# A change to a kernel

A Trainium2 kernel in Tile. Each change is traced through the code before it is run; then its result is given, and at the end why.

## The inputs

From the reference program:

~~~python
D_MODEL = 1024
BATCH = 1
SEQ = 1024
DEPTH = 2
EPS = 1e-6
MEM_LEN = 256
N_BRANCH = 4
A_WIDTH = 256
A_GROUPS = 4
A_GROUP_DIM = A_WIDTH // A_GROUPS
A_CHUNK = 128
B_HEADS = 8
B_NOPE = 64
B_ROPE = 32
B_QK_DIM = B_NOPE + B_ROPE
B_VDIM = 64
B_Q_RANK = 768
B_KV_RANK = 256
B_WIDTH = B_HEADS * B_VDIM
ATTN_BLOCK = 128
ROPE_THETA = 10000.0
C_WIDTH = 256
C_GROUP = 16
C_GROUPS = C_WIDTH // C_GROUP
C_STATE = 64
M_HEADS = 4
M_HEAD_DIM = 64
M_WIDTH = M_HEADS * M_HEAD_DIM
IN_SIZES = (A_WIDTH, A_WIDTH, A_WIDTH,
            B_Q_RANK, B_KV_RANK, B_ROPE, B_WIDTH,
            C_WIDTH, C_WIDTH,
            M_WIDTH, M_WIDTH,
            N_BRANCH * D_MODEL)
IN_WIDTH = sum(IN_SIZES)
kernel_name = "hybrid_gated_gmlp_mla_s5_memxattn"
~~~

The reference program's inputs, by name, type and shape:

~~~text
x: float32 [1, 1024, 1024]
mem: float32 [1, 256, 1024]
positions: int32 [1, 1024]
norm_g: float32 [2, 1024]
w_in: float32 [2, 1024, 7456]
b_merge: float32 [2, 4096]
a_norm_g: float32 [2, 256]
a_w_s: float32 [2, 4, 128, 128]
a_b_s: float32 [2, 4, 128]
b_q_norm_g: float32 [2, 768]
b_kv_norm_g: float32 [2, 256]
b_w_uq: float32 [2, 768, 768]
b_w_ukv: float32 [2, 256, 1024]
b_qk_g_q: float32 [2, 96]
b_qk_g_k: float32 [2, 96]
c_a_re: float32 [2, 16, 64]
c_a_im: float32 [2, 16, 64]
c_log_dt: float32 [2, 16]
c_b_re: float32 [2, 16, 64, 16]
c_b_im: float32 [2, 16, 64, 16]
c_c_re: float32 [2, 16, 16, 64]
c_c_im: float32 [2, 16, 16, 64]
c_d: float32 [2, 256]
c_w_glu: float32 [2, 256, 256]
c_b_glu: float32 [2, 256]
m_norm_g: float32 [2, 1024]
m_w_kv: float32 [2, 1024, 512]
m_qk_g_q: float32 [2, 64]
m_qk_g_k: float32 [2, 64]
w_br_a: float32 [2, 256, 1024]
w_br_b: float32 [2, 512, 1024]
w_br_c: float32 [2, 256, 1024]
w_br_m: float32 [2, 256, 1024]
w_out: float32 [2, 1024, 1024]
~~~

## The kernel

This version passes the check below. Parts that the changes do not touch are left out, as marked.

~~~python
import math
from contextlib import ExitStack
import concourse.bass as bass
import concourse.tile as tile
from concourse import mybir
from concourse.masks import make_identity
F32 = mybir.dt.float32
F32R = mybir.dt.float32r
BF16 = mybir.dt.bfloat16
I32 = mybir.dt.int32
AF = mybir.ActivationFunctionType
ALU = mybir.AluOpType
AX = mybir.AxisListType
MUL, ADD, SUB = ALU.mult, ALU.add, ALU.subtract
P = 128
D = 1024
S = 1024
EPS = 1e-6
NEG = -1.0e30
TWO_PI = 2.0 * math.pi
C1 = 6.28125
C2 = 1.9350051879882812e-3
C3 = TWO_PI - C1 - C2
MAGIC = 12582912.0
GELU_C = math.sqrt(2.0 / math.pi)
GELU_A = 0.044715
QK_SCALE = 96.0 ** -0.5
M_SCALE = 64.0 ** -0.5
B_CKV, B_CQ, B_CIN, B_BG, B_MG, B_CG, B_AU, B_AG, B_MQ, B_MRG = 0, 2, 8, 10, 14, 16, 18, 20, 22, 24
BR_KT = (2, 4, 2, 2)
BR_OFF = (0, 2, 6, 8)
CONSTS = (("norm_g", 8), ("b_merge", 32), ("gq_norm", 6), ("gkv_norm", 2), ("b_glu", 2), ("gm_norm", 8), ("gmq", 1), ("gmk", 1),
          ("b_s", 4), ("c_d", 16), ("c_a_re", 8), ("c_a_im", 8), ("c_log_dt", 8), ("gq_nope", 1), ("gk_nope", 1),
          ("gq_x1", 1), ("gq_x2", 1), ("gk_rope", 32))
class Trunk:
    def __init__(self, ctx, tc, a, out, depth):
        self.tc, self.nc, self.a, self.out, self.L = tc, tc.nc, a, out, depth
        mk = lambda **k: ctx.enter_context(tc.tile_pool(**k))
        self.cp = mk(name="cp", bufs=1)
        self.up = mk(name="up", bufs=NU)
        self.wp = mk(name="wp", bufs=2)
        self.bp = mk(name="bp", bufs=NBW)
# ... lines 43 to 45 left out
        self.pmm = mk(name="pmm", bufs=2, space=bass.MemoryType.PSUM)
        self.ptr = mk(name="ptr", bufs=2, space=bass.MemoryType.PSUM)
        self.dp = mk(name="dp", bufs=1, space=bass.MemoryType.DRAM)
        self.nid = 0
    def _n(self, base):
        self.nid += 1
        return f"{base}_{self.nid}"
    def U(self, base="u", dt=F32):
        n = self._n(base)
        UNAMES.add(n)
        return self.up.tile([P, 1024], dt, tag="u", name=n)
    def C(self, shape, base, dt=F32):
        n = self._n(base)
        return self.cp.tile(shape, dt, tag=n, name=n)
    def ss(self, n, base="s"):
        assert n <= 64
        t = self.sp.tile([P, 64], F32, tag="ss", name=self._n(base))
        return t[:, :n]
    def mm(self):
        return self.pmm.tile([P, 1024], F32, tag="mm", name=self._n("mm"))
    def tr(self):
        return self.ptr.tile([P, 512], F32, tag="tr", name=self._n("tr"))
    def pv(self):
        return self.ppv.tile([P, 512], F32, tag="pv", name=self._n("pv")) if self.ppv else self.tr()
    def psum(self, ctx, first):
        mk = lambda n, b: ctx.enter_context(self.tc.tile_pool(name=n, bufs=b, space=bass.MemoryType.PSUM))
        self.pbg = mk("pbg", 2 if first else 1)
        self.ppv = None if first else mk("ppv", 1)
    def tt(self, out, x, y, op, eng=None):
        (eng or self.nc.vector).tensor_tensor(out=out, in0=x, in1=y, op=op)
    def ts(self, out, x, s1, op0, s2=None, op1=None, eng=None):
        kw = {} if op1 is None else {"op1": op1}
        (eng or self.nc.vector).tensor_scalar(out=out, in0=x, scalar1=s1, scalar2=s2, op0=op0, **kw)
    def stt(self, out, x, s, y, op0, op1):
        self.nc.vector.scalar_tensor_tensor(out=out, in0=x, scalar=s, in1=y, op0=op0, op1=op1)
    def act(self, out, x, f, **k):
        self.nc.scalar.activation(out, x, f, **k)
    def split(self, hi, lo, src, gain=None, sub_eng=None):
        if gain is None:
            self.act(hi, src, AF.Copy)
            self.tt(lo, src, hi.bitcast(F32), SUB, eng=sub_eng)
        elif isinstance(gain, float):
            self.act(hi, src, AF.Copy, scale=gain)
            self.stt(lo, src, gain, hi.bitcast(F32), MUL, SUB)
        else:
            self.act(hi, src, AF.Identity, scale=gain)
            self.stt(lo, src, gain, hi.bitcast(F32), MUL, SUB)
    def rsqrt(self, x, n):
        y, h, t = self.ss(n, "ry"), self.ss(n, "rh"), self.ss(n, "rt")
        self.ts(y.bitcast(I32), x.bitcast(I32), 1, ALU.arith_shift_right)
        self.ts(y.bitcast(I32), y.bitcast(I32), -1, MUL, 0x5F3759DF, ADD)
        self.ts(h, x, -0.5, MUL)
        for _ in range(3):
            self.tt(t, y, y, MUL)
            self.tt(t, t, h, MUL)
            self.stt(y, t, 1.5, y, ADD, MUL)
        return y
    def sincos(self, sin, cos, x, n, tmp):
        k, r, b = tmp
        self.ts(k, x, 1.0 / TWO_PI, MUL, MAGIC, ADD)
        self.ts(k, k, MAGIC, SUB)
        self.stt(r, k, -C1, x, MUL, ADD)
        self.stt(r, k, -C2, r, MUL, ADD)
        self.stt(r, k, -C3, r, MUL, ADD)
        self.ts(r, r, math.pi, ALU.min, -math.pi, ALU.max)
        self.act(sin, r, AF.Sin)
        self.stt(b, r, -1.0, r, MUL, ALU.max)
        self.act(cos, b, AF.Sin, scale=-1.0, bias=self.half_pi)
    def wsplit(self, ap, n, gains=None, keep=False, bg=False, raw=None, eng=None):
        raw = (self.wraw(bg) if raw is None else raw)[:, :n]
        self.nc.sync.dma_start(out=raw, in_=ap)
        hi, lo = (self.U("wkh", F32R), self.U("wkl", F32R)) if keep else self.wpair(bg)
        if gains is None:
            self.nc.vector.tensor_copy(hi[:, :n], raw)
            self.tt(lo[:, :n], raw, hi[:, :n].bitcast(F32), SUB, eng=eng or self.nc.gpsimd)
        else:
            m = n // len(gains)
            for k, g in enumerate(gains):
                sl = slice(k * m, (k + 1) * m)
                self.split(hi[:, sl], lo[:, sl], raw[:, sl], gain=g)
        return hi, lo
    def wraw(self, bg=False):
        if bg:
            return self.bp.tile([P, 1024], F32, tag="br", bufs=1, name=self._n("br"))
        return self.wp.tile([P, 1024], F32, tag="wr", name=self._n("wr"))
    def wpair(self, bg=False):
        pool, x = (self.bp, "b") if bg else (self.wp, "w")
        return [pool.tile([P, 1024], F32R, tag=x + t, name=self._n(x + t)) for t in "hl"]
    def mmr(self, out, lhsT, rhs, start, stop):
        self.nc.tensor.matmul(out, lhsT, rhs, start=start, stop=stop)
    def block(self, w, xs, nkt):
        ps = self.mm()
        self.block_into(ps, w, 0, xs, nkt)
        return ps
    def block_into(self, ps, w, woff, xs, nkt, kts=None):
        hi, lo = w
        for kt in kts or range(nkt):
            sl = slice(woff + kt * P, woff + (kt + 1) * P)
            xh, xl = xs[kt]
            for j, (wa, xa) in enumerate(((hi, xh), (hi, xl), (lo, xh))):
                for h in range(2):
                    self.mmr(ps[:, h * 512:(h + 1) * 512], wa[:, sl], xa[:, h * 512:(h + 1) * 512],
                             kt == 0 and j == 0, kt == nkt - 1 and j == 2)
    def half_block(self, ps, w, xs, hs):
        hi, lo = w
        for kt in range(8):
            sl = slice(kt * P, (kt + 1) * P)
            xh, xl = xs[kt]
            self.mmr(ps, hi[:, sl], xh[:, hs], kt == 0, False)
            self.mmr(ps, hi[:, sl], xl[:, hs], False, False)
            self.mmr(ps, lo[:, sl], xh[:, hs], False, kt == 7)
    def cm(self, l, bi, xs):
        return self.block(self.wsplit(self.a["w_cm"][l, bi], 1024), xs, 8)
    def load_consts(self):
        a, L = self.a, self.L
        n = a["consts"].shape[1]
        pk = self.C([P, n], "consts")
        self.nc.sync.dma_start(out=pk, in_=a["consts"])
        at = 0
        for name, w in CONSTS:
            setattr(self, name, pk[:, at:at + w * L])
            at += w * L
        self.invf = pk[:, at:at + 16]
        self.invf_col = pk[:, at + 16:at + 17]
    def setup(self):
        nc, a, L = self.nc, self.a, self.L
        C = self.C
        self.ident = C([P, P], "ident")
        make_identity(nc, self.ident)
        self.identb = C([P, P], "identb", BF16)
        make_identity(nc, self.identb)
        self.ones = C([P, 1], "ones")
        nc.vector.memset(self.ones, 1.0)
        self.onesr = C([P, P], "onesr", F32R)
        nc.vector.tensor_copy(self.onesr, self.ones.to_broadcast([P, P]))
        self.zerob = C([P, P], "zerob", BF16)
        nc.gpsimd.memset(self.zerob, 0.0)
        self.maskb = C([P, P], "maskb", BF16)
        nc.gpsimd.memset(self.maskb, 0.0)
        nc.gpsimd.affine_select(out=self.maskb, in_=self.maskb, pattern=[[-1, P]], compare_op=ALU.is_ge,
                                fill=NEG, base=0, channel_multiplier=1)
        self.half_pi = C([P, 1], "hpi")
        nc.gpsimd.memset(self.half_pi, math.pi / 2)
        self.sel2, self.sel8 = C([P, 2], "sel2"), C([P, 8], "sel8")
        for sel, n, w in ((self.sel2, 2, 64), (self.sel8, 8, 16)):
            nc.gpsimd.memset(sel, 1.0)
            nc.gpsimd.affine_select(out=sel, in_=sel, pattern=[[-w, n]], compare_op=ALU.is_ge, fill=0.0,
                                    base=0, channel_multiplier=1)
            nc.gpsimd.affine_select(out=sel, in_=sel, pattern=[[w, n]], compare_op=ALU.is_ge, fill=0.0,
                                    base=w - 1, channel_multiplier=-1)
        self.cscr = self.dp.tile([256, 8, P], F32, name="cscr")
        self.yscr = self.dp.tile([256, 8, P], F32, name="yscr")
        self.gscr = self.dp.tile([2, P, S], F32, name="gscr")
        self.qscr = self.dp.tile([2, P, S], F32, name="qscr")
        self.xscr = self.dp.tile([8, P, S], F32, name="xscr")
        self.kscr = self.dp.tile([8, 96, S], F32, name="kscr")
        self.vscr = self.dp.tile([8, P, 8, 64], F32, name="vscr")
        self.q2scr = self.dp.tile([8, 96, S], F32, name="q2scr")
        self.rkscr = self.dp.tile([64, P], F32, name="rkscr")
        self.tabscr = self.dp.tile([2, P, S], F32, name="tabscr")
        self.ybscr = self.dp.tile([4, P, S], F32, name="ybscr")
        self.bgscr = self.dp.tile([len(BG), P, S], F32, name="bgscr")
        self.ysscr = self.dp.tile([8, P, S], F32, name="ysscr")
        self.riscr = self.dp.tile([6, 16, P], F32, name="riscr")
        self.ymscr = self.dp.tile([2, P, S], F32, name="ymscr")
    def setup_tables(self):
        nc, a, L = self.nc, self.a, self.L
        C = self.C
        shift = self.U("shift").rearrange("p (k j) -> p k j", k=8)
        nc.gpsimd.memset(shift, 0.0)
        idv = self.ident.rearrange("p (c s) -> p c s", c=16)
        for k in range(8):
            nc.vector.tensor_copy(shift[:, k].rearrange("p (c s) -> p c s", c=16)[:, :, 0:8 - k], idv[:, :, k:8])
        self.shscr = self.dp.tile([P, S], F32, name="shscr")
        nc.sync.dma_start(out=self.shscr, in_=shift.rearrange("p k j -> p (k j)"))
        self.bm_half, self.bg_half = C([P, 32 * L], "bmh"), C([P, 2 * L], "bgh")
        self.ts(self.bm_half, self.b_merge, 0.5, MUL)
        self.ts(self.bg_half, self.b_glu, 0.5, MUL)
        self.gqk = C([P, L], "gqk")
        self.tt(self.gqk, self.gq_nope, self.gk_nope, MUL)
# ... lines 226 to 230 left out
        av = ang[:, 0:128].rearrange("p (t f) -> p t f", t=8)
        self.tt(av, posf.unsqueeze(2).to_broadcast([P, 8, 16]), invf.unsqueeze(1).to_broadcast([P, 8, 16]), MUL)
        self.cos, self.sin = C([P, P], "cos"), C([P, P], "sin")
        self.sincos(self.sin, self.cos, ang[:, 0:128], 128,
                    [ang[:, 128 * (i + 1):128 * (i + 2)] for i in range(3)])
        n = 8 * L
        are, aim, ldt = self.c_a_re, self.c_a_im, self.c_log_dt
# ... lines 238 to 254 left out
        for m in (1, 2, 4):
            q = [t4[:, i * 256:i * 256 + m * n].rearrange("p (k n) -> p k n", k=m) for i in range(4)]
            xr, xi = pr[:, 1:m + 1, :], pi[:, 1:m + 1, :]
            br = pr[:, m, :].unsqueeze(1).to_broadcast([P, m, n])
            bi = pi[:, m, :].unsqueeze(1).to_broadcast([P, m, n])
            self.tt(q[0], xr, br, MUL)
            self.tt(q[1], xi, bi, MUL)
# ... lines 262 to 267 left out
        for k in range(3):
# ... lines 269 to 273 left out
            self.tt(xo, p0, p1, SUB)
            self.ts(yo, p2, 2.0, MUL)
            x, y = xo, yo
        self.fr, self.fi = C([P, n], "fr"), C([P, n], "fi")
        nr, den, p0, p1 = v[18:22]
        self.ts(nr, pr[:, 1, :], -1.0, ADD)
        ni = pi[:, 1, :]
        self.tt(p0, are, are, MUL)
# ... lines 282 to 292 left out
    def make_xg(self, l, c, xt):
        hi, lo = self.U(f"xh{c}", F32R), self.U(f"xl{c}", F32R)
        self.split(hi, lo, xt, gain=self.norm_g[:, l * 8 + c:l * 8 + c + 1])
# ... lines 296 to 306 left out
        self.xg.append((hi, lo))
    def tok_sums(self, acc, nt=8):
        ps = self.pv()
        for t in range(nt):
            self.nc.tensor.matmul(ps[:, t:t + 1], acc[:, t * P:(t + 1) * P], self.ones, start=True, stop=True)
        return ps[:, :nt]
    def inv_rms(self, sums, n, width, pre=None):
        m = self.ss(n, "ms")
        if pre is None:
            self.ts(m, sums, 1.0 / width, MUL, EPS, ADD)
            return self.rsqrt(m, n)
        q = self.ss(n, "q")
        self.tt(q, pre, pre, MUL)
        self.tt(m, sums, q, MUL)
        self.ts(m, m, 1.0 / width, MUL, EPS, ADD)
        r = self.rsqrt(m, n)
        self.tt(r, r, pre, MUL)
        return r
    def keep(self, src, n, base):
        t = self.lp.tile([P, n], F32, tag=base, name=self._n(base))
        self.nc.vector.tensor_copy(t, src)
        return t
    def x_stats(self):
        self.rs = self.keep(self.inv_rms(self.tok_sums(self.xacc), 8, D), 8, "rs")
    def x_rows(self):
        hi, lo = self.U("dgh", F32R), self.U("dgl", F32R)
        v = lambda x: x.rearrange("p (t j) -> p t j", t=8)
        wide = lambda x: x.unsqueeze(2).to_broadcast([P, 8, P])
        ident = self.ident.unsqueeze(1).to_broadcast([P, 8, P])
# ... lines 336 to 354 left out
        v3 = lambda i: sb[:, i * 128:(i + 1) * 128].rearrange("p (a c) -> p a c", a=8)
# ... lines 356 to 364 left out
        up = [sd[:, i * 64:(i + 1) * 64].rearrange("p (a s) -> p a s", a=8) for i in range(4)]
# ... lines 366 to 377 left out
    def s5_tables(self, l, q):
        nc = self.nc
        bbr, bbi, Cr, Ci, up, cbr, cbi, gs = self.s5v
# ... lines 381 to 384 left out
        t0, t1 = hv(self.U("st"))
# ... lines 386 to 413 left out
        G = gs[:, q * 128:(q + 1) * 128]
# ... lines 415 to 454 left out
    def s5_input(self, l):
        w = self.wcin if l == 0 else [self.wsplit(self.a["w_cm"][l, B_CIN + b], 1024) for b in range(2)]
        ps = [self.mm() for _ in range(2)]
        for kt in range(8):
            for b in range(2):
                self.block_into(ps[b], w[b], 0, self.xg, 8, (kt,))
        res = []
        for b in range(2):
            cr = self.U("cr")
            self.act(cr, ps[b], AF.Copy)
            res.append(cr)
        return res
    def s5_spread(self, cin):
        for b, cr in enumerate(cin):
            ct = self.U("ct")
            self.tt(ct.rearrange("p (s j) -> p j s", s=8), cr.rearrange("p (j s) -> p j s", s=8),
                    self.rsb.rearrange("p (j s) -> p j s", s=8), MUL)
            self.nc.sync.dma_start(out=self.cscr[b * P:(b + 1) * P].rearrange("c s j -> c (s j)"), in_=ct)
# ... lines 473 to 568 left out
        pv = ps.rearrange("p (t w) -> p t w", t=2)
        sq = self.U("ksq")
        sqv = sq[:, 0:512].rearrange("p (t w) -> p t w", t=2)
        self.act(sqv, pv[:, :, 0:256], AF.Square)
        ssk = self.ss(8, "ssk")
        nc.vector.reduce_sum(out=ssk.rearrange("p (t h) -> p t h", t=2),
                             in_=sqv.rearrange("p t (h d) -> p t h d", h=4), axis=AX.X)
        pre = self.ss(8, "pre")
        nc.vector.tensor_copy(pre.rearrange("p (t h) -> p t h", t=2), rsm.unsqueeze(2).to_broadcast([P, 2, 4]))
        rk = self.inv_rms(ssk, 8, 64, pre)
# ... lines 579 to 601 left out
    def mq_stage(self, l):
        nc = self.nc
        ssm, sqs = self.ss(32, "ssm"), []
# ... lines 605 to 614 left out
        pre = self.ss(32, "pre")
        nc.vector.tensor_copy(pre.rearrange("p (t h) -> p t h", t=8), self.rs.unsqueeze(2).to_broadcast([P, 8, 4]))
        r = self.inv_rms(ssm, 32, 64, pre)
        self.mqs = self.lp.tile([P, 32], F32, tag="mqs", name=self._n("mqs"))
        self.ts(self.mqs, r, M_SCALE, MUL)
    def krope(self, l):
# ... lines 621 to 626 left out
        self.tt(w[:, :, 1], raw, w[:, :, 0].bitcast(F32), SUB)
        ps = self.mm()
        for kt in range(8):
            xh, xl = self.xg[kt]
# ... lines 631 to 638 left out
        self.tt(kc[0:64, :], ps[0:64, :], self.rsb[0:64, :], MUL)
        pt = self.tr()
        for t in range(8):
            nc.tensor.transpose(pt[:, t * 64:(t + 1) * 64], kc[0:64, t * P:(t + 1) * P], self.ident[0:64, 0:64])
        v = [kr[:, i * 256:(i + 1) * 256] for i in range(4)]
        krv, k2, m1, m2 = [x.rearrange("p (t f) -> p t f", t=8) for x in v]
        ptv = pt.rearrange("p (t n f) -> p t n f", t=8, n=2)
        self.act(krv, ptv[:, :, 0], AF.Copy)
        self.tt(krv, ptv[:, :, 1], krv, ADD)
        self.tt(k2, krv, krv, MUL)
        self.sspe = self.lp.tile([P, 8], F32, tag="sspe", name=self._n("sspe"))
        nc.vector.reduce_sum(out=self.sspe, in_=k2, axis=AX.X)
        self.krot = self.lp.tile([P, 8, 32], F32, tag="krot", name=self._n("krot"))
# ... lines 652 to 656 left out
    def rope_key_tables(self, l):
        rt = self.U("rt")[:, 0:512].rearrange("p (n t a f) -> p n t a f", n=2, t=8, a=2)
        g = self.gk_rope[:, l * 32:(l + 1) * 32]
        res = []
        for k, tab in enumerate((self.cos, self.sin)):
            for h in range(2):
                self.tt(rt[:, k, :, h, :], tab.rearrange("p (t f) -> p t f", t=8),
                        g[:, h * 16:h * 16 + 16].unsqueeze(1).to_broadcast([P, 8, 16]), MUL)
            res.append(rt[:, k].rearrange("p t a f -> p t (a f)"))
        return res
    def rope_query_setup(self):
        nc = self.nc
        c, s = self.U("ropec"), self.U("ropes")
        pos, x = self.U("pos", I32), self.U("ang")
        nc.sync.dma_start(out=pos, in_=self.a["pos_b"])
        nc.vector.tensor_copy(x, pos)
        self.ts(x, x, self.invf_col, MUL)
        self.sincos(s, c, x, S, [self.U("rk"), self.U("rr"), self.U("rb")])
        for k, t in enumerate((c, s)):
            nc.sync.dma_start(out=self.tabscr[k], in_=t)
    def rope_query_tables(self):
        res = []
        for k in range(2):
            t = self.U("ropet")
            self.nc.sync.dma_start(out=t, in_=self.tabscr[k])
            res.append(t)
        return res
    def latents(self, l, first, n, base, gain, between=()):
        res = []
        for b in range(n):
            ps = self.cm(l, first + b, self.xg)
            if b < len(between):
                for f in between[b]:
                    f()
                self.mark(f"{base}{l}")
            hi, lo = self.U(f"{base}h{b}", F32R), self.U(f"{base}l{b}", F32R)
            if b == 0:
                acc = self.U(base + "acc")
                self.act(acc, ps, AF.Square)
            else:
                sq = self.U(base + "sq")
                self.act(sq, ps, AF.Square)
                self.tt(acc, acc, sq, ADD, eng=self.nc.gpsimd)
            self.split(hi, lo, ps, gain=gain[:, l * n + b:l * n + b + 1])
            res.append((hi, lo))
        return res, acc
    def head_sums(self, sq, sel, n):
        ps = self.pv()
        for t in range(8):
            self.nc.tensor.matmul(ps[:, t * n:(t + 1) * n], sq[:, t * P:(t + 1) * P], sel, start=True, stop=True)
        return ps[:, 0:8 * n].rearrange("p (t h) -> p t h", t=8)
    def q_stage(self, l, qacc):
        nc = self.nc
        c, s = self.rope_query_tables()
        w = lambda b: self.wsplit(self.a["b_w_uq"][l, b], 768)
        g = [t[:, l:l + 1] for t in (self.gq_x1, self.gq_x2)]
        dst = self.q2scr
        ps1 = self.block(w(0), self.cq, 6)
        ps2 = self.block(w(1), self.cq, 6)
        o1, t1, o2, t2 = [self.U("qr") for _ in range(4)]
        self.stt(o1, ps1, g[0], c, MUL, MUL)
        self.stt(t2, ps1, g[0], s, MUL, MUL)
        self.stt(t1, ps2, g[1], s, MUL, MUL)
        self.stt(o2, ps2, g[1], c, MUL, MUL)
        self.tt(o1, o1, t1, SUB, eng=nc.gpsimd)
        self.tt(o2, o2, t2, ADD, eng=nc.gpsimd)
        sq1, sq2 = self.U("qsq"), self.U("qsq")
        self.act(sq1, ps1, AF.Square)
        self.act(sq2, ps2, AF.Square)
        self.tt(sq1, sq1, sq2, ADD)
        for x, o in enumerate((o1, o2)):
            nc.sync.dma_start(out=dst[:, 64 + 16 * x:80 + 16 * x], in_=o)
        ssr = self.lp.tile([P, 64], F32, tag="ss64", name=self._n("ssr"))
        self.qs = []
        def scales(p, sq):
            if p < 0:
                self.alq = self.keep(self.inv_rms(self.tok_sums(qacc), 8, 768, self.rs), 8, "alq")
                nc.vector.tensor_copy(ssr.rearrange("p (h t) -> p t h", h=8), self.head_sums(sq1, self.sel8, 8))
                return
            ssq = self.ss(16, "ssq")
            sv = ssq.rearrange("p (h t) -> p t h", h=2)
            self.tt(sv, self.head_sums(sq, self.sel2, 2),
                    ssr.rearrange("p (h t) -> p t h", h=8)[:, :, 2 * p:2 * p + 2], ADD)
            pre = self.ss(16, "pre")
            nc.vector.tensor_copy(pre.rearrange("p (h t) -> p h t", h=2), self.alq.unsqueeze(1).to_broadcast([P, 2, 8]))
            r = self.inv_rms(ssq, 16, 96, pre)
            qs = self.lp.tile([P, 16], F32, tag=f"qs{p}", name=self._n("qs"))
            self.ts(qs, r, QK_SCALE, MUL)
            self.qs.append(qs)
        last = (-1, None)
        for p in range(4):
            ps = self.block(w(2 + p), self.cq, 6)
            sq = self.U("qsq")
            self.act(sq, ps, AF.Square)
            q = self.U("q")
            self.ts(q, ps, self.gqk[:, l:l + 1], MUL)
            nc.sync.dma_start(out=dst[2 * p:2 * p + 2, 0:64], in_=q)
            scales(*last)
            last = (p, sq)
        scales(*last)
    def v_stage(self, l):
        nc = self.nc
        wh, wl = self.wsplit(self.a["b_w_v"][l], 1024)
        for t in range(8):
            ps = self.tr()
            xsl = slice(t * P, (t + 1) * P)
            for kt in range(2):
                wsl = slice(kt * 512, (kt + 1) * 512)
                xh, xl = self.ckv[kt]
                self.mmr(ps, xh[:, xsl], wh[:, wsl], kt == 0, False)
                self.mmr(ps, xl[:, xsl], wh[:, wsl], False, False)
                self.mmr(ps, xh[:, xsl], wl[:, wsl], False, kt == 1)
            vt = self.U("vt")
            self.ts(vt[:, 0:512], ps, self.bkv[:, t:t + 1], MUL)
            nc.sync.dma_start(out=self.vscr[:, :, t, :].rearrange("h p d -> p h d"), in_=vt[:, 0:512].rearrange("p (h d) -> p h d", h=8))
    def k_stage(self, l, between):
        nc = self.nc
        w = self.wsplit(self.a["b_w_k"][l], 1024)
        kraw, sqs = [], []
        ssk = self.lp.tile([P, 64], F32, tag="ss64", name=self._n("ssk"))
        def sums(p):
            nc.vector.tensor_copy(ssk[:, p * 16:(p + 1) * 16].rearrange("p (h t) -> p t h", h=2),
                                  self.head_sums(sqs[p], self.sel2, 2))
        for p in range(4):
            ps = self.mm()
            self.block_into(ps, w, p * 256, self.ckv, 2)
            sq = self.U("ksq")
            self.act(sq, ps, AF.Square)
            sqs.append(sq)
            kr = self.U("kraw")
            self.act(kr, ps, AF.Copy)
            kraw.append(kr)
            if p:
                sums(p - 1)
        between()
        sums(3)
        v3 = lambda x: x.rearrange("p (h t) -> p h t", h=8)
        b8 = self.bkv.unsqueeze(1).to_broadcast([P, 8, 8])
        bb = self.ss(64, "bb")
        self.tt(v3(bb), b8, b8, MUL)
        self.tt(ssk, ssk, bb, MUL)
        self.tt(v3(ssk), v3(ssk), self.sspe.unsqueeze(1).to_broadcast([P, 8, 8]), ADD)
        self.ts(ssk, ssk, 1.0 / 96.0, MUL, EPS, ADD)
        rk = self.keep(self.rsqrt(ssk, 64), 64, "rk")
        fk = self.ss(64, "fk")
        self.tt(v3(fk), v3(rk), b8, MUL)
        pt = self.tr()
        nc.tensor.transpose(pt[0:64, 0:P], fk, self.ident)
        fr = self.U("fkr")[0:64, 0:P]
        nc.vector.tensor_copy(fr, pt[0:64, 0:P])
        nc.sync.dma_start(out=self.rkscr, in_=fr)
        rows = self.rkscr.rearrange("(h t) j -> h (t j)", h=8)
        rbs = []
        for p in range(4):
            rb = self.U("rkb")
            nc.sync.dma_start(out=rb, in_=rows[2 * p:2 * p + 2, :].unsqueeze(1).to_broadcast([2, 64, S]))
            rbs.append(rb)
        for x in range(2):
            kro = self.U("kro")
            self.tt(kro.rearrange("p (t h f) -> p t h f", t=8, h=8),
                    self.krot[:, :, x * 16:x * 16 + 16].unsqueeze(2).to_broadcast([P, 8, 8, 16]),
                    rk.rearrange("p (h t) -> p t h", h=8).unsqueeze(3).to_broadcast([P, 8, 8, 16]), MUL, eng=nc.gpsimd)
            kt = self.U("krt")
            for tg in range(2):
                pt = self.tr()
                for j in range(4):
                    t = 4 * tg + j
                    nc.tensor.transpose(pt[:, j * P:(j + 1) * P], kro[:, t * P:(t + 1) * P], self.ident)
                self.act(kt[:, tg * 512:(tg + 1) * 512], pt, AF.Copy)
            nc.sync.dma_start(out=self.kscr[:, 64 + 16 * x:80 + 16 * x], in_=kt)
        for p in range(4):
            self.tt(kraw[p], kraw[p], rbs[p], MUL)
            nc.sync.dma_start(out=self.kscr[2 * p:2 * p + 2, 0:64], in_=kraw[p])
    def fetch(self, src, pair=None, raw=None, sub_eng=None):
        n = src.shape[0]
        raw = self.wraw() if raw is None else raw
        self.nc.sync.dma_start(out=raw[0:n], in_=src)
        hi, lo = pair or (self.U("fh", F32R), self.U("fl", F32R))
        self.split(hi[0:n], lo[0:n], raw[0:n], sub_eng=sub_eng or self.nc.gpsimd)
        return hi, lo
    def load_head(self, h):
        k = self.fetch(self.kscr[h])
        raw, v = self.wraw(), self.U("v", F32R)
        raw = raw[:, 0:512]
        self.nc.sync.dma_start(out=raw, in_=self.vscr[h].rearrange("p t d -> p (t d)"))
        vv = v.rearrange("p (t k d) -> p k t d", t=8, k=2)
        self.split(vv[:, 0], vv[:, 1], raw.rearrange("p (t d) -> p t d", t=8), sub_eng=self.nc.gpsimd)
        return k, v
    def load_q(self, h):
        return self.fetch(self.q2scr[h], self.wpair())
    def attn_scores(self, head, b, qt, kT):
        nc = self.nc
        kh, kl = kT
        qs, hq = self.qs[head // 2], head % 2
        res = []
        for j in range(2):
            t = 2 * b + j
            n = (t + 1) * P
            qh, ql = [x[0:96, t * P:(t + 1) * P] for x in qt]
            ps = self.mm()
            for c0 in range(0, n, 512):
                w = max(min(512, n - c0), 256)
                o = ps[:, c0:c0 + w]
                last = c0 + 512 >= n
                self.mmr(o, qh, kh[0:96, c0:c0 + w], True, False)
                self.mmr(o, qh, kl[0:96, c0:c0 + w], False, False)
                self.mmr(o, ql, kh[0:96, c0:c0 + w], False, not last)
            self.mmr(ps[:, n - P:n], self.identb, self.maskb, False, True)
            mx, nm = self.ss(1, "mx"), self.ss(1, "nm")
            sc = qs[:, hq * 8 + t:hq * 8 + t + 1]
            nc.vector.reduce_max(out=mx, in_=ps[:, 0:n], axis=AX.X)
            self.stt(nm, mx, -1.0, sc, MUL, MUL)
            res.append((ps, n, nm, sc, self.asum[:, hq * 8 + t:hq * 8 + t + 1]))
        return res
    def attn_probs(self, scores):
        pts = []
        for ps, n, nm, sc, sm in scores:
            pr = self.U("pr")
            self.act(pr[:, 0:n], ps[:, 0:n], AF.Exp, bias=nm, scale=sc, accum_out=sm)
            pts.append(pr)
        return pts
    def sum_rows(self, sums, dst):
        nc = self.nc
        ri = self.ss(16, "ri")
        nc.vector.reciprocal(out=ri, in_=sums)
        pt = self.tr()
        nc.tensor.transpose(pt[0:16, 0:P], ri, self.ident)
        rows = self.U("rows")
        nc.vector.tensor_copy(rows[0:16, 0:P], pt[0:16, 0:P])
        nc.sync.dma_start(out=dst, in_=rows[0:16, 0:P])
    def attn_values(self, hh, b, pts, v, y, mid):
        nc = self.nc
# ... lines 889 to 904 left out
        def add(s2, pu):
            for sj in range(2):
                st = 2 * s2 + sj
                vs = v[:, st * P:(st + 1) * P]
                ph, pl = pu[:, sj * 256:sj * 256 + 256], pu[:, 512 + sj * 256:512 + sj * 256 + 256]
                self.mmr(o, vs, ph, st == 0, False)
                self.mmr(o, vs, pl, False, st == 2 * b + 1)
# ... lines 912 to 922 left out
    def fold(self, y, o, hh):
        a, b = slice(hh * 64, hh * 64 + 64), slice(64 - hh * 64, 128 - hh * 64)
        for i in range(0, y.shape[1], 256):
            tmp = self.yp.tile([P, 256], F32, tag="yt", name=self._n("yt"))
            self.act(tmp[a], o[b, i:i + 256], AF.Copy)
            self.tt(y[a, i:i + 256], o[a, i:i + 256], tmp[a], ADD)
    def mem_q(self, head):
        nc = self.nc
        raw, q = self.wraw(), self.U("mq", F32R)
        hs = slice(head % 2 * 64, head % 2 * 64 + 64)
        nc.sync.dma_start(out=raw, in_=self.qscr[head // 2, hs].unsqueeze(0).to_broadcast([2, 64, S]))
        self.act(q, raw, AF.Copy)
        self.tt(q[64:128], raw[64:128], q[64:128].bitcast(F32), SUB)
        return q
# ... lines 937 to 951 left out
    def mem_probs(self, scores, sm):
        ps, nm, sc = scores
        pr = self.U("mpr")
        for j in range(4):
            self.act(pr[:, j * 256:(j + 1) * 256], ps[:, j * 256:(j + 1) * 256], AF.Exp,
                     bias=nm[:, j:j + 1], scale=sc[:, j:j + 1], accum_out=sm[:, j:j + 1])
        return pr
    def mem_values(self, head, c, pr, y):
        nc = self.nc
        pus = []
        for mt in range(2):
            pt = self.tr()
            for j in range(4):
                nc.tensor.transpose(pt[:, j * P:(j + 1) * P], pr[:, j * 256 + mt * P:j * 256 + (mt + 1) * P], self.ident)
            pu = self.U("pT", F32R)
            self.split(pu[:, 0:512], pu[:, 512:1024], pt)
            pus.append(pu)
        o = self.pv()
        for mt in range(2):
            vs = self.mv[:, mt, head]
# ... lines 972 to 974 left out
    def mem_attention(self, l):
        steps = [(h, c) for h in range(4) for c in range(2)]
        qts = {}
        msum = self.lp.tile([P, 64], F32, tag="ss64", name=self._n("msum"))
        sums = [msum[:, 16 * p:16 * p + 16] for p in range(2)]
        def front(i):
            h, c = steps[i]
            at = h % 2 * 8 + 4 * c
            return self.mem_probs(self.mem_scores(h, c, qts[h]), sums[h // 2][:, at:at + 4])
        self.mark(f"mem{l}")
        qts[0] = self.mem_q(0)
        pr = front(0)
        for i, (h, c) in enumerate(steps):
            self.mark(f"mem{l}")
            if c == 0 and h < 3:
                qts[h + 1] = self.mem_q(h + 1)
            nxt = front(i + 1) if i + 1 < len(steps) else None
            if h % 2 == 0 and c == 0:
                y = self.U("ym")
            self.mem_values(h, c, pr, y)
            if h % 2 == 1 and c == 1:
                self.nc.sync.dma_start(out=self.ymscr[h // 2], in_=y)
                self.sum_rows(sums[h // 2], self.riscr[4 + h // 2])
            pr = nxt
            yield
    def attention(self, l):
        steps = [(h, b) for h in range(8) for b in range(4)]
        kv, qts, ys = {}, {}, {}
        sums = self.lp.tile([P, 64], F32, tag="ss64", name=self._n("asum"))
        def load(i):
            if i >= len(steps):
                return
            h, b = steps[i]
            if b == 0:
                qts[h] = self.load_q(h)
                kv[h] = self.load_head(h)
        def scores(i):
            h, b = steps[i]
            self.asum = sums[:, h // 2 * 16:h // 2 * 16 + 16]
            self.mark(f"scores{l}")
            return self.attn_scores(h, b, qts[h], kv[h][0])
        for i in range(3):
            load(i)
        pr = self.attn_probs(scores(0))
        for i, (h, b) in enumerate(steps):
            load(i + 3)
            nxt = scores(i + 1) if i + 1 < len(steps) else None
            if h not in ys:
                ys[h] = ys[h + 1] = self.U("yb")
            box = []
            def mid():
                if nxt is not None:
                    self.mark(f"probs{l}")
                    box.append(self.attn_probs(nxt))
                    self.mark(f"values{l}")
            self.mark(f"values{l}")
            self.attn_values(h % 2, b, pr, kv[h][1], ys[h], mid)
            if h % 2 == 1 and b == 3:
                self.nc.sync.dma_start(out=self.ybscr[h // 2], in_=ys[h])
                self.sum_rows(sums[:, h // 2 * 16:h // 2 * 16 + 16], self.riscr[h // 2])
                self.bg_gate(l, 1, h // 2)
            pr = box[0] if box else None
    def cmn(self, l, bi):
        t = self.U("cmn")
        self.tt(t, self.cm(l, bi, self.xg), self.rsb, MUL)
        return t
    def background(self, l, bi, bias=None, y=None, ri=None, dst=None):
        nc = self.nc
        ft = lambda n, dt=F32: self.fp.tile([P, S], dt, tag="ft", name=self._n(n))
        low = lambda: self.tc.high_priority(offset=-LOW)
        with self.tc.high_priority(offset=-600):
            hi, lo = self.wsplit(self.a["w_cm"][l, bi], 1024, bg=True)
        x = ft("bgx")
        for h in range(2):
            hs = slice(h * 512, (h + 1) * 512)
            with low():
                ps = self.pbg.tile([P, 512], F32, tag="bg", name=self._n("bg"))
                self.half_block(ps, (hi, lo), self.xg, hs)
            self.tt(x[:, hs], ps, self.rsb[:, hs], MUL)
        with low():
            if y is None:
                self.act(x, x, AF.Tanh, scale=0.5, bias=bias)
                nc.sync.dma_start(out=dst, in_=x)
                return
            sg = ft("bgs")
            self.act(sg, x, AF.Tanh, scale=0.5)
            self.stt(x, sg, 1.0, x, ADD, MUL)
            yt = ft("bgy")
            nc.sync.dma_start(out=yt, in_=y)
            if bi in (B_CG, B_CG + 1):
                xv = x.rearrange("p (j s) -> p j s", s=8)
                self.stt(xv, xv, 0.125, yt.rearrange("p (s j) -> p j s", s=8), MUL, MUL)
            else:
                self.stt(x, x, 0.5, yt, MUL, MUL)
                rb = ft("bgr")
                nc.sync.dma_start(out=rb, in_=ri.rearrange("(h t) j -> h (t j)", h=2).unsqueeze(1).to_broadcast([2, 64, S]))
                self.tt(x, x, rb, MUL)
            nc.sync.dma_start(out=dst, in_=x)
    def bg_gate(self, l, br, b):
        bi = {1: B_BG, 2: B_CG, 3: B_MG}[br] + b
        y = {1: self.ybscr, 2: self.gscr, 3: self.ymscr}[br][b]
        self.mark(f"bgnd{l}")
        ri = {1: 0, 2: 0, 3: 4}[br] + b
        self.background(l, bi, y=y, ri=self.riscr[ri], dst=self.ysscr[BR_OFF[br] - 2 + b])
    def bg_merge(self, l, i, c):
        at = l * 32 + 8 * i + c
        self.mark(f"bgnd{l}")
        self.background(l, B_MRG + 8 * i + c, bias=self.bm_half[:, at:at + 1], dst=self.bgscr[BG.index((i, c))])
    def gated(self, br, own):
        ys = []
        for b in range(BR_KT[br]):
            pair = None
            if b < min(own, 2):
                pair = self.wpair(True)
            elif b < own:
                pair = [self.fp.tile([P, S], F32R, tag="ft", name=self._n("ys")) if 2 * b + k < 7 else self.U("ys", F32R)
                        for k in range(2)]
            ys.append(self.fetch(self.ysscr[BR_OFF[br] - 2 + b], pair, self.wraw(True), self.nc.vector))
        return ys
    def silu2(self, l, bi):
        x = self.cmn(l, bi)
        sg = self.U("sg")
        self.act(sg, x, AF.Tanh, scale=0.5)
        self.stt(sg, sg, 1.0, x, ADD, MUL)
        return sg
    def gelu2(self, out, x, tmp):
        self.act(tmp, x, AF.Square)
        self.ts(tmp, tmp, GELU_A, MUL, 1.0, ADD)
        self.tt(tmp, tmp, x, MUL)
        self.act(tmp, tmp, AF.Tanh, scale=GELU_C)
        self.stt(out, tmp, 1.0, x, ADD, MUL)
    def branch_a(self, l):
        nc = self.nc
        w = [self.wsplit(self.a["w_av"][l][:, c * 1024:(c + 1) * 1024], 1024, keep=True, eng=nc.vector) for c in range(2)]
        ga = self.U("ga")[:, 0:256]
        nc.sync.dma_start(out=ga, in_=self.a["a_norm_g"][l])
        vh = [self.U("avh", F32R) for _ in range(2)]
        vl = [self.U("avl", F32R) for _ in range(2)]
        for tg in range(2):
            ps = self.mm()
            for j in range(4):
                t = 4 * tg + j
# ... lines 1117 to 1126 left out
            self.tt(v.rearrange("p (t c) -> p t c", t=4), ps.rearrange("p (t c) -> p t c", t=4),
                    self.rs[:, 4 * tg:4 * tg + 4].unsqueeze(2).to_broadcast([P, 4, 256]), MUL)
            self.gelu2(v, v, tmp)
            self.act(tmp, v, AF.Square, scale=0.5)
            s4 = self.ss(4, "avs")
            nc.vector.reduce_sum(out=s4, in_=tmp.rearrange("p (t c) -> p t c", t=4), axis=AX.X)
            r = self.inv_rms(s4, 4, 256)
# ... lines 1134 to 1180 left out
        return ya
    def merge(self, l, i, ys, first=False, last=False, ahead=None):
        nc = self.nc
        kt = BR_KT[i]
# ... lines 1185 to 1190 left out
        def weights(c):
            off = (BR_OFF[i] * 8 + c * kt) * P
            return self.wsplit(self.a["w_br"][l][:, off:off + 1024], 1024, keep=True, raw=self.wraw(last),
                               eng=nc.vector if first and c == 0 else None)
        nxt = weights(0)
        for c in range(8):
            if ahead and ahead[0] == c:
                res = ahead[1]()
            if c % per == 0:
                wbr = nxt
            if c % per == per - 2 and c < 6:
                nxt = weights(c + 2)
            if (i, c) in BG:
                g = self.U("gate")
                nc.sync.dma_start(out=g, in_=self.bgscr[BG.index((i, c))])
            else:
                g = self.cmn(l, B_MRG + 8 * i + c)
                self.act(g, g, AF.Tanh, scale=0.5, bias=self.bm_half[:, l * 32 + 8 * i + c:l * 32 + 8 * i + c + 1])
            psy = self.mm()
            self.block_into(psy, wbr, (c % per) * kt * P, ys, kt)
            if first:
                m = self.U(f"merged{c}")
                self.stt(m, g, 1.0, psy, ADD, MUL)
                self.mg.append(m)
            else:
                self.stt(g, g, 1.0, psy, ADD, MUL)
                self.tt(self.mg[c], self.mg[c], g, ADD, eng=None if last else nc.gpsimd)
            if last:
                hi, lo = self.U(f"mh{c}", F32R), self.U(f"ml{c}", F32R)
                self.split(hi, lo, self.mg[c], gain=0.5)
                self.mgs.append((hi, lo))
        return res
    def mark(self, n):
        MARKS.append((self.nid + 1, n))
    def run(self):
        nc, a = self.nc, self.a
        warm = self.ss(1, "warm")
        nc.vector.memset(warm, 0.0)
        self.act(warm, warm, AF.Tanh)
# ... lines 1230 to 1233 left out
        for c in range(8):
            nc.sync.dma_start(out=xs[c], in_=a["xT"][c])
            if c == 0:
                self.wcin.append(self.wsplit(a["w_cm"][0, B_CIN + 1], 1024))
        for c in range(8):
            self.make_xg(0, c, xs[c])
        self.mark("setup")
        self.setup()
        for l in range(self.L):
            part = ExitStack()
            self.psum(part, True)
            src = a["xT"] if l == 0 else self.xscr
            dst = self.out if l == self.L - 1 else self.xscr
# ... lines 1247 to 1253 left out
            self.mark(f"ckv{l}")
            self.ckv, kacc = self.latents(l, B_CKV, 2, "kv", self.gkv_norm, ((self.x_rows, lambda: self.s5_spread(cin)),))
            for i, c in BG[:NB1]:
                self.bg_merge(l, i, c)
# ... lines 1258 to 1260 left out
            self.mark(f"mq{l}")
            self.krope(l)
            self.mq_stage(l)
            self.bkv = self.keep(self.inv_rms(self.tok_sums(kacc), 8, 256, self.rs), 8, "bkv")
            def scan(q):
                self.mark(f"s5scan{l}")
                self.s5_scan(l, q, st[q])
            def glu():
                self.mark(f"glu{l}")
                self.s5_glu(l)
            scan(0)
            self.mark(f"s5tab{l}")
            st[1] = self.s5_tables(l, 1)
            self.mark(f"k{l}")
            self.k_stage(l, lambda: self.v_stage(l))
            scan(1)
            self.mark(f"memkv{l}")
            self.mem_kv(l)
            glu()
            if l == 0:
                self.mark("setup")
                self.rope_query_setup()
            for b in range(2):
                self.bg_gate(l, 2, b)
            for _ in self.mem_attention(l):
                pass
            for b in range(2):
                self.bg_gate(l, 3, b)
            for i, c in BG[NB1:NB2]:
                self.bg_merge(l, i, c)
            self.mark(f"cq{l}")
            self.cq, qacc = self.latents(l, B_CQ, 6, "cq", self.gq_norm)
            self.mark(f"qproj{l}")
            self.q_stage(l, qacc)
            part.close()
            part = ExitStack()
            self.psum(part, False)
            for i, c in BG[NB2:]:
                self.bg_merge(l, i, c)
            self.attention(l)
            self.mark(f"brA{l}")
            ysa = self.branch_a(l)
            self.mark(f"mergeA{l}")
            ys = self.merge(l, 0, ysa, first=True, ahead=(AH[0], lambda: self.gated(2, 2)))
            self.mark(f"mergeC{l}")
            ys = self.merge(l, 2, ys, ahead=(AH[1], lambda: self.gated(3, 0)))
            self.mark(f"mergeM{l}")
            ys = self.merge(l, 3, ys, ahead=(AH[2], lambda: self.gated(1, 4)))
            self.mark(f"mergeB{l}")
            self.merge(l, 1, ys, last=True)
            self.mark(f"out{l}")
            for c in range(8):
                xr = self.U("xres")
                nc.sync.dma_start(out=xr, in_=src[c])
                w = self.wsplit(a["w_out"][l, c], 1024)
                if l == self.L - 1 and c == 7:
                    for h in range(2):
                        hs = slice(h * 512, (h + 1) * 512)
                        ps = self.tr()
                        self.half_block(ps, w, self.mgs, hs)
                        self.tt(xr[:, hs], xr[:, hs], ps, ADD)
# ... lines 1322 to 1326 left out
                if l < self.L - 1:
                    self.make_xg(l + 1, c, xr)
            part.close()
NU = 35
AH = (6, 4, 3)
NBW = 2
LOW = 100000
BG = [(1, c) for c in range(8)] + [(3, c) for c in range(6, 8)]
NB1 = 9
NB2 = 10
MARKS = []
UNAMES = set()
def trunk_kernel(tc, a, out, depth=2):
    with ExitStack() as ctx:
        t = Trunk(ctx, tc, a, out, depth)
        t.lp = ctx.enter_context(tc.tile_pool(name="lp", bufs=1))
        t.run()
def _layout(i):
    import numpy as np
    f = {k: np.asarray(v) for k, v in i.items()}
    L = f["w_in"].shape[0]
    A = np.ascontiguousarray
# ... lines 1349 to 1355 left out
    r["inv_freq"] = np.concatenate([np.broadcast_to(freq, (P, half)), np.tile(freq, 8)[:, None]], axis=1)
    r["pos_b"] = A(np.broadcast_to(f["positions"], (P, S)))
    def pcol(v, n):
        return A(v.reshape(L, n, P).transpose(2, 0, 1).reshape(P, L * n))
# ... lines 1360 to 1365 left out
    r["gmq"] = A(np.tile(f["m_qk_g_q"].T, (2, 1)))
    r["gmk"] = A(np.tile(f["m_qk_g_k"].T, (2, 1)))
    r["b_s"] = A(f["a_b_s"].transpose(2, 0, 1).reshape(P, L * 4))
    r["c_d"] = A(np.repeat(f["c_d"].reshape(L, 16, 16).transpose(2, 0, 1).reshape(16, L * 16), 8, axis=0))
    r["gq_nope"] = np.tile(f["b_qk_g_q"][:, :64].T, (2, 1))
    r["gk_nope"] = np.tile(f["b_qk_g_k"][:, :64].T, (2, 1))
    r["gq_x1"] = np.tile(f["b_qk_g_q"][:, 64:80].T, (8, 1))
    r["gq_x2"] = np.tile(f["b_qk_g_q"][:, 80:96].T, (8, 1))
    r["gk_rope"] = np.broadcast_to(f["b_qk_g_k"][:, 64:].reshape(1, L * 32), (P, L * 32))
    def st(v):
        return A(v.reshape(L, 8, 2, 64).transpose(2, 3, 0, 1).reshape(P, L * 8))
    r["c_a_re"] = st(f["c_a_re"])
    r["c_a_im"] = st(f["c_a_im"])
    r["c_log_dt"] = st(np.broadcast_to(f["c_log_dt"][:, :, None], (L, 16, 64)))
    r["consts"] = A(np.concatenate([r.pop(n) for n, _ in CONSTS] + [r.pop("inv_freq")], axis=1))
    def stb(v):
        return v.reshape(L, 8, 2, 64, 16).transpose(0, 2, 3, 1, 4).reshape(L, P, 128)
# ... lines 1383 to 1386 left out
    at = 0
# ... lines 1388 to 1391 left out
    def kmaj(v, kt):
        return A(v.reshape(L, kt, P, -1).transpose(0, 2, 1, 3).reshape(L, P, -1))
    def blocks(v, kt, n):
        return A(v.reshape(L, kt, P, -1, n).transpose(0, 3, 2, 1, 4).reshape(L, -1, P, kt * n))
# ... lines 1396 to 1412 left out
    br = []
# ... lines 1414 to 1418 left out
def kernel(**inputs):
# ... lines 1420 to 1425 left out
    for name, v in arrs.items():
        arrays[f"in_{name}_dram"] = v
        aps[name] = nc.dram_tensor(f"in_{name}_dram", v.shape, mybir.dt.from_np(v.dtype), kind="ExternalInput").ap()
    out = nc.dram_tensor("out_0_dram", (8, P, S), F32, kind="ExternalOutput").ap()
# ... lines 1430 to 1435 left out
~~~

## The check

Each version is built for the chip and then run in the instruction-level simulator with its race detector on. The run must end, and the outputs must be finite and agree with the reference within bounds. A version can fail by a data race, a semaphore race, a deadlock, NaN or inf, wrong values, a read of memory that it has not written, or a refusal by the build. The simulator fills memory that was never written with NaN and refuses most reads of bytes that still belong to an earlier tile. Tile gives a tile its slot at its first write; tiles of one tag take their slots in the order in which the code first writes them, while other ready work may be reordered; a deadlock over slots is found when the kernel is built.

## Change 1, to the kernel above

~~~diff
--- before.py
+++ after.py
@@ -1042,7 +1042,7 @@
         nc = self.nc
         ft = lambda n, dt=F32: self.fp.tile([P, S], dt, tag="ft", name=self._n(n))
         low = lambda: self.tc.high_priority(offset=-LOW)
-        with self.tc.high_priority(offset=-600):
+        with self.tc.high_priority(offset=-1000):
             hi, lo = self.wsplit(self.a["w_cm"][l, bi], 1024, bg=True)
         x = ft("bgx")
         for h in range(2):
@@ -1282,16 +1282,16 @@
                 self.rope_query_setup()
             for b in range(2):
                 self.bg_gate(l, 2, b)
-            for _ in self.mem_attention(l):
-                pass
-            for b in range(2):
-                self.bg_gate(l, 3, b)
             for i, c in BG[NB1:NB2]:
                 self.bg_merge(l, i, c)
             self.mark(f"cq{l}")
             self.cq, qacc = self.latents(l, B_CQ, 6, "cq", self.gq_norm)
             self.mark(f"qproj{l}")
             self.q_stage(l, qacc)
+            for _ in self.mem_attention(l):
+                pass
+            for b in range(2):
+                self.bg_gate(l, 3, b)
             part.close()
             part = ExitStack()
             self.psum(part, False)
~~~

### Trace

1. Hunks, in order.
   - `background`: the priority offset of the weight load goes from -600 to -1000. It touches tags `br` (1 slot), `bh` and `bl` (2 each).
   - `run`: `mem_attention` and `bg_gate(l, 3, b)` move from before `bg_merge(BG[NB1:NB2])`, `latents(B_CQ)` and `q_stage` to after them, still inside the first PSUM part. Affected: tag `u` (35 slots), `wr`, `mm`, `tr`, `bg`, `yt`, `ss`, `ss64`, `qscr`, `ymscr`, `riscr`, `ysscr` and the `bp`/`fp` tags.

2. Offset. Does -1000 break a dependency? It only changes priority among ready work. `br`, `bh` and `bl` are still first written in code order, and the loads read only inputs. Closed.

3. Tag `ss64` in `lp` has `bufs=1`. The old order is ssk, msum, ssr, asum; the new one is ssk, ssr, msum, asum. The last read of `ssr` is in `scales(3)`, before `msum` is written. `msum` ends at its second `sum_rows`, before `attention`. No overlap, so no cycle here.

4. DRAM and PSUM. `ymscr[0:2]` and `riscr[4:6]` are written by `mem_attention` and read by `bg_gate(l, 3, b)`, which still follows. `qscr` is filled before `k_stage`. In the first part `self.ppv` is None, so `pv()` uses `tr`, as at the old site. `self.mqs`, `self.qs` and `alq` have their own `lp` tags. Closed.

5. Does anything now live longer in `u`? `mem_kv` still runs before `glu()`, and `self.mv` is read in `mem_values` by `vs = self.mv[:, mt, head]`. The memory keys and values must now survive `latents(B_CQ, 6)` and all of `q_stage`. The bodies of `mem_kv`, `mem_scores`, and part of `x_rows` (where `rsb` is presumably made) are left out, so their pool has to be bounded by space.

6. Sizes per partition. `rsb` is used against [P, 1024] F32: 4096 bytes. Values: 2 memory tiles x 4 heads x 128 columns (hi and lo, 64 each) x 4 = 4096 bytes. Keys: 4 heads x 256 positions x 64 dims, hi and lo, fill 128 partitions x 1024 F32: at least 4096 bytes.

7. Room outside `u`. The Trainium skill's SBUF page gives about 208 KiB usable. `up` 35 x 4 = 140 KiB; `wp` 3 tags x 2 x 4 = 24; `bp` 4 + 8 + 8 = 20; `fp` at least 3 x 4 = 12, since `gated(1, 4)` holds indices 4, 5 and 6 in `ft` together. Sum 196 KiB, leaving 12288 bytes.
   `cp` takes at least consts (140 x 2 + 17) x 4 = 1188, ident 512, identb 256, onesr 512, zerob 256, maskb 256, cos and sin 1024, bmh 256: 4260. That leaves at most 8028 bytes, before `krot` (1024), `ss` and `yt`. Two 4096-byte tiles need 8192. So at most one of `rsb`, keys and values has room outside `u` in a tag of its own; likely at least two hold `u` slots.

8. Count of `u` in `q_stage`, taken when `t1` is first written.
   - `xg`: 8 pairs = 16, still needed by later merges and backgrounds.
   - `cq`: 6 pairs = 12, read until block `w(5)`.
   - `qacc`: 1, read only in `scales(-1, None)` after the p=0 block.
   - `c` and `s`: 2; `c` is still needed by `o2`, `s` by `t1` itself.
   - `o1`, `t2`, `t1`: 3; `o1` waits for `t1`, `t2` waits for `o2`.
   Total 34 without `rsb`, keys and values.

9. Check against the old code. There the keys and values were dead before `cq`, so 34 plus `rsb` is 35 = `NU`, an exact fit. At `o2`, `t1` and `s` can already be released, so the count does not rise.

10. New count: 34 plus at least two = 36 or more, against 35 slots; with all three in `u`, 37. Could an early release help? The slots of keys and values are released by `mem_scores` and `mem_values`. Those need `U("mq")` and `U("mpr")`, which come later in the `u` order than `qr`. `t1` (or an earlier `qr` or rope tile) waits for a slot, and the readers that would free one wait behind it. `xg`, `cq` and `qacc` also have their remaining readers after this point. The circle does not depend on priorities.

11. Weighing. Steps 2 to 4 close. The `u` shortage is met on every schedule of layer 0, while slots are assigned, before any data is computed. The remaining doubt is the unprinted placement in `mem_kv`, which the byte sum in step 7 bounds for tags of their own. The forecast is a deadlock over `u` slots found by the build.

Verdict before the run: it deadlocks (chance of passing: 6 in 100).

### Result

The version deadlocked.

~~~text
DeadlockException: Deadlock detected!
Tile mm_497_3139 (needed by I-3140, InstMatmult from kernel.py::135) is waiting for a slot of tag 'mm' of pool 'pmm' (bufs=2); all of that tag's slots are held by mm_482_3035, mm_486_3078.
Tile wh_524_3309 (needed by I-3311, InstTensorCopy from kernel.py::119) is waiting for a slot of tag 'wh' of pool 'wp' (bufs=2); all of that tag's slots are held by wh_495_3135, wh_509_3225.
Tile qr_490_3118 (needed by I-3120, InstTensorScalarPtr from kernel.py::80) is waiting for a slot of tag 'u' of pool 'up' (bufs=35); all of that tag's slots are held by cqh0_439_2709, cqh1_446_2770, cqh2_453_2832, cqh3_460_2894, cqh4_467_2956, cqh5_474_3018, cql0_440_2710, cql1_447_2771, cql2_454_2833, cql3_461_2895, cql4_468_2957, cql5_475_3019, mk2_389_2368, mkl_390_2369, mv_387_2358, qr_487_3115, ropet_477_3025, ropet_478_3027, rsb_85_528, xh0_17_120, xh1_20_126, xh2_23_133, xh3_26_140, xh4_29_147, xh5_32_154, xh6_35_161, xh7_38_168, xl0_18_121, xl1_21_127, xl2_24_134, xl3_27_141, xl4_30_14 [cut]
Tile wr_563_3512 (needed by I-3514, InstDMACopy from kernel.py::933) is waiting for a slot of tag 'wr' of pool 'wp' (bufs=2); all of that tag's slots are held by wr_523_3307, wr_538_3391.
Tile br_1257_6307 (needed by I-6308, InstDMACopy from kernel.py::116) is waiting for a slot of tag 'br' of pool 'bp' (bufs=1); all of that tag's slots are held by br_1128_5766.
Tile bh_1129_5768 (needed by I-5770, InstTensorCopy from kernel.py::119) is waiting for a slot of tag 'bh' of pool 'bp' (bufs=2); all of that tag's slots are held by bh_839_4608, bh_984_5188.
If the tiles on a line above must be live at the same time, raise bufs= for their tag or give some of them another tag.
  line 1430, in kernel: with tile.TileContext(nc) as tc:
~~~

## Trying a fix

Step 10 found it. On the `u` line `qr_490_3118` waits while the cut holder list shows `mk2`, `mkl`, `mv`, `rsb_85`, twelve `cq` tiles, `qr_487`, two `ropet` and `xg`. `cqacc` is absent, so `t1` needs 37 slots. Two must leave `u`; the two `ropet` tiles can use `ft`.

~~~diff
--- before.py
+++ after.py
@@ -678,5 +678,5 @@
         res = []
         for k in range(2):
-            t = self.U("ropet")
+            t = self.fp.tile([P, S], F32, tag="ft", name=self._n("ropet"))
             self.nc.sync.dma_start(out=t, in_=self.tabscr[k])
             res.append(t)
~~~

At `t1`, `u` holds 16 `xg`, `rsb`, three memory tiles, 12 `cq` and `o1`, `t2`, `t1`: 35 of 35. `t1` is freed before `o2` is written, and later squares fit too. `ft` needs two slots, likely within its three or more, and earlier backgrounds in that tag need nothing from `q_stage`. No pool grows. The remaining risks are the exact fit and the unprinted `fp` declaration; both look small. Chance of passing: 87 in 100.

The patched version passed the check.

The pass confirms that 35 `u` slots suffice once both tables use `ft`, and that `fp`, declared on left-out lines, holds them; the patched version was not run on a chip. The patch cures the fault and keeps the move. It leaves no spare `u` slot at `t1`, and tables and backgrounds now share `ft` in code order. No run tested the -1000 offset alone.

## Why change 1 failed

The deciding rule is in the stated check: a tag's tiles take slots in the code order of their first writes, so once all of the tag's slots are held and a tile waits for one, a reader that waits for a later tile of the tag cannot free a slot for it. Before the change, memory attention stood ahead of `cq`, so the memory keys and values were dead by `q_stage`, whose need at `t1` was then 34 of 35. After it, their three tiles are still live there, and their readers wait for later `u` tiles.

On a chip. The build stops while the instructions are being ordered, so no program exists and nothing reaches a chip.

The trace in hindsight. Step 5 found what lives longer, and step 7 bounded the left-out placement of `rsb`, keys and values in bytes. The result settles that doubt: all are in `u`, as four tiles.

Step 8 is false in "Total 34 without `rsb`, keys and values": `cqacc` is absent from the holders, likely because the ready `tok_sums` matmuls ran early, so the total is 33. Step 9's "34 plus `rsb` is 35 = `NU`, an exact fit" becomes 34, one spare. Step 10 is false in "`xg`, `cq` and `qacc` also have their remaining readers after this point", since `qacc` had none left. Its "with all three in `u`, 37" gives the right number only by cancelling errors: the keys take two tiles, so the count is 33 + 4, not 34 + 3. Its lower bound, "34 plus at least two = 36 or more", does not follow either: 33 plus two is 35, which fits, so the byte bound alone did not show the shortage and the holder list does. The stop came at `t2`, the 36th, which step 10 allowed as "an earlier `qr`". Step 4's `qscr` writer rests on left-out lines.

To carry over. When a stage is moved past others that share a pool tag, count every tile whose last reader moves with it as live at each first write in between, add the tiles already live there, and compare with `bufs`; drop a tile whose ready readers can already have run.
